# A change to a kernel

A Trainium2 kernel in raw Bass. Each change is traced through the code before it is run; then its result is given, and at the end why.

## The inputs

From the reference program:

~~~python
D_MODEL = 1024
BATCH = 1
SEQ = 2048
DEPTH = 2
BLOCK = 128
MLA_HEADS = 6
MLA_Q_RANK = 192
MLA_KV_RANK = 128
MLA_NOPE = 64
MLA_ROPE = 32
MLA_V = 64
DIFF_HEADS = 4
DIFF_QK = 32
DIFF_V = 64
SWA_HEADS = 6
SWA_KV_HEADS = 2
SWA_DIM = 64
WINDOW = 128
W_MLA = MLA_HEADS * MLA_V
W_DIFF = DIFF_HEADS * DIFF_V
W_SWA = SWA_HEADS * SWA_DIM
D_MIX = W_MLA + W_DIFF + W_SWA
IN_SIZES = (MLA_Q_RANK, MLA_KV_RANK, MLA_ROPE,
            DIFF_HEADS * 2 * DIFF_QK, DIFF_HEADS * 2 * DIFF_QK, W_DIFF,
            W_SWA, SWA_KV_HEADS * SWA_DIM, SWA_KV_HEADS * SWA_DIM,
            D_MIX)
D_IN = sum(IN_SIZES)
REL_BUCKETS = 32
REL_MAX_DIST = 128
BIAS_HEADS = DIFF_HEADS + SWA_HEADS
ROPE_THETA = 10000.0
DEEPNORM_ALPHA = (2 * DEPTH) ** 0.25
DEEPNORM_BETA = (8 * DEPTH) ** -0.25
kernel_name = "hymba_style_mla_diff_swa_encoder"
_drawn_inputs = setup_inputs
def setup_inputs(seed: int = 0) -> dict:
    key = jax.random.key(seed)
    ks = jax.random.split(key, 14)
    f32 = jnp.float32
    nrm = lambda k, shape, sc: jax.random.normal(k, shape, f32) * sc
    return {
        "x": nrm(ks[0], (BATCH, SEQ, D_MODEL), 1.0),
        "w_in": nrm(ks[1], (DEPTH, D_MODEL, D_IN), D_MODEL ** -0.5),
        "mla_q_norm": 1.0 + nrm(ks[2], (DEPTH, MLA_Q_RANK), 0.02),
        "mla_kv_norm": 1.0 + nrm(ks[3], (DEPTH, MLA_KV_RANK), 0.02),
        "mla_w_uq": nrm(ks[4], (DEPTH, MLA_Q_RANK, MLA_HEADS * (MLA_NOPE + MLA_ROPE)), MLA_Q_RANK ** -0.5),
        "mla_w_ukv": nrm(ks[5], (DEPTH, MLA_KV_RANK, MLA_HEADS * (MLA_NOPE + MLA_V)), MLA_KV_RANK ** -0.5),
        "diff_lambda": nrm(ks[6], (DEPTH, 4, DIFF_QK), 0.1),
        "diff_subln": 1.0 + nrm(ks[7], (DEPTH, DIFF_V), 0.02),
        "swa_sink": nrm(ks[8], (DEPTH, SWA_HEADS), 0.5),
        "rel_bias": nrm(ks[9], (REL_BUCKETS, BIAS_HEADS), 0.3),
        "w_out": nrm(ks[10], (DEPTH, D_MIX, D_MODEL), DEEPNORM_BETA * D_MIX ** -0.5),
        "ln_g": 1.0 + nrm(ks[11], (DEPTH, D_MODEL), 0.02),
        "ln_b": nrm(ks[12], (DEPTH, D_MODEL), 0.02),
    }
def setup_inputs(seed=0):
    import zlib
    import numpy as np
    out = dict(_drawn_inputs(seed))
    spreads = {}
    factors = {'mla_q_norm': 8.0,
     'mla_kv_norm': 8.0,
     'mla_w_uq': 3.834,
     'mla_w_ukv': 3.647,
     'diff_lambda': 8.0,
     'diff_subln': 8.0,
     'swa_sink': 64.0,
     'rel_bias': 4.791}
    for name, (base, spread) in spreads.items():
        noise = np.random.default_rng([zlib.crc32(name.encode()), seed]).standard_normal(out[name].shape)
        drawn = base * np.exp(spread * noise) if base else spread * noise
        out[name] = __import__('jax').numpy.asarray(drawn.astype(out[name].dtype))
    for name, factor in factors.items():
        out[name] = (out[name] * factor).astype(out[name].dtype)
    return out
~~~

## The kernel

This version passes the check below. Parts that the changes do not touch are left out, as marked.

~~~python
import math
from contextlib import ExitStack
import numpy as np
import concourse.bass as bass
from concourse import mybir
ALU = mybir.AluOpType
ACT = mybir.ActivationFunctionType
F32 = mybir.dt.float32
F32R = mybir.dt.float32r
AX = mybir.AxisListType
ds = bass.ds
DEPTH = 2
SEQ = 2048
D = 1024
P = 128
KD = D // P
NB = SEQ // P
CH = 512
NCH = SEQ // CH
MLA_HEADS, Q_RANK, KV_RANK, NOPE, ROPE, DV = 6, 192, 128, 64, 32, 64
DIFF_HEADS, DIFF_QK = 4, 32
SWA_HEADS, SWA_KV, SWA_DIM, WINDOW = 6, 2, 64, 128
GRP = SWA_HEADS // SWA_KV
D_MIX = (MLA_HEADS + DIFF_HEADS + SWA_HEADS) * DV
REL_BUCKETS, REL_MAX_DIST = 32, 128
# ... lines 26 to 39 left out
O_ROWS, SUMS = 4, 4
def lam_init(layer):
    return 0.8 - 0.6 * math.exp(-0.3 * layer)
def build(nc, x, w_in, w_lat, w_val, q_norm, kv_norm, w_uq, w_uk, w_uv, lam_vecs, subln, sink, rel_bias,
# ... lines 44 to 60 left out
    with ExitStack() as top:
        ident = top.enter_context(nc.sbuf_tensor("ident", [P, P], F32))
        ident_r = top.enter_context(nc.sbuf_tensor("ident_r", [P, P], F32R))
        ones = top.enter_context(nc.sbuf_tensor("ones", [P, P], F32))
        psum = top.enter_context(nc.psum_tensor("psum", [P, 8, 512], F32))
# ... lines 66 to 87 left out
    def sem(n):
        used.append(nc.alloc_semaphore(f"{name}_{n}"))
        return used[-1]
# ... lines 91 to 97 left out
def carried(shared, layer, ahead):
    nc = shared[0]
    sb = lambda n, shape, dt=F32: ahead.enter_context(nc.sbuf_tensor(f"carry{layer}_{n}", shape, dt))
    GROUP = 3 * P
# ... lines 102 to 160 left out
def input_projection(shared, layer, carry, c_ident, x, w_in, w_lat, w_val, q_norm, kv_norm, w_uq, w_uk, w_uv, c_rope, c_rope_tok,
                     raw_d, split_d, mq_d, mk_d, kr_d, v_d):
    nc, top, ident, ident_r, ones, psum = shared
    ctx, sb, sem, two = stage(shared, f"in{layer}")
    GROUP = 3 * P
    HALF, HB = SEQ // 2, NB // 2
# ... lines 167 to 169 left out
    QW, KW = MLA_HEADS * (NOPE + 2 * ROPE), MLA_HEADS * DV
    WSLOTS, SLOTS = 2, 3
    XT, LAT, VAL, CT, USE = 0, 2, 3, 4, 5
# ... lines 173 to 202 left out
    slot_of, stored_before, totals_ = {}, {}, [0] * SLOTS
    for n, (job, stores) in enumerate(order):
        slot_of[job], stored_before[job] = n % SLOTS, totals_[n % SLOTS]
# ... lines 206 to 220 left out
    with ctx:
# ... lines 222 to 244 left out
        GROUPS = [(wl_hi, wl_lo, w_lat, 0, 0), (wl_hi, wl_lo, w_lat, 1, 1), (wv_hi, wv_lo, w_val, 0, 2),
# ... lines 246 to 292 left out
        with nc.Block() as block:
# ... lines 294 to 468 left out
            def _(pe):
# ... lines 470 to 485 left out
                def latent(c, part):
                    pe.wait_ge(c_lo_ready, 4 * (c + 1))
                    for n in USE_PARTS[part]:
# ... lines 489 to 493 left out
                        if kind == "value":
                            for i, (p, w) in enumerate(((0, ukv_hi), (1, ukv_hi), (0, ukv_lo))):
                                last = nc.tensor.matmul(use_bank(u)[:, 0:KW], c_turned[:, p, 2, at * P:(at + 1) * P],
                                                        w[:, 1, :], start=(i == 0), stop=(i == 2))
                        else:
# ... lines 499 to 504 left out
                            for i, (w, p, (wb, cb, rows)) in enumerate(terms):
                                last = nc.tensor.matmul(use_bank(u), w[0:rows, wb, col:col + P], c_turned[0:rows, p, cb, :],
                                                        start=(i == 0), stop=(i == len(terms) - 1))
                        last.then_inc(use_psum, 1)
                def tile(g):
                    t, s = g % N_TILES, g % WSLOTS
                    pe.wait_ge(w_lo_ready, g + 1)
                    old = g - ring(g)
# ... lines 513 to 521 left out
                    for ch in range(2):
                        for k in range(KD):
                            for n, (w, xt) in enumerate(((w_hi, x_hi), (w_hi, x_lo), (w_lo, x_hi))):
                                last = nc.tensor.matmul(psum[:, tile_slot(g) + ch, :], w[:, s, k, :],
# ... lines 526 to 547 left out
                for hf in range(2):
                    for b in range(hf * HB, (hf + 1) * HB):
# ... lines 550 to 579 left out
                        for a in range(3):
                            last = nc.tensor.transpose(psum[:, CT, a * P:(a + 1) * P], c_tok[:, b % 2, a * P:(a + 1) * P],
# ... lines 582 to 598 left out
            def _(act):
# ... lines 600 to 605 left out
                def latent(c, part):
                    def high(kind, n):
# ... lines 608 to 610 left out
                        if kind == "turn":
# ... lines 612 to 614 left out
                            src = rot_a[rows, :]
                        else:
                            u = c * NU + use_at[kind, n]
                            act.wait_ge(use_psum, u + 1)
                            src = use_bank(u)
# ... lines 620 to 641 left out
                def group(n):
                    hi, lo, src, part, piece = GROUPS[n]
# ... lines 644 to 709 left out
            def _(dve):
# ... lines 711 to 715 left out
                def latent(c):
# ... lines 717 to 735 left out
                    first, second = slice(0, 2 * ROPE), slice(2 * ROPE, P)
# ... lines 737 to 740 left out
                def group(n):
                    hi, lo, src, part, piece = GROUPS[n]
# ... lines 743 to 835 left out
def latent_attention(shared, layer, tables, carry, lam_vecs, split_d, band_d, side_d, block_d,
                     mq_d, mk_d, kr_d, v_d, o_d):
    nc, top, ident, ident_r, ones, psum = shared
    ctx, sb, sem, two = stage(shared, f"mla{layer}")
    K, H = NOPE + ROPE, MLA_HEADS
    HALF = SEQ // 2
    UNITS, STEPS = 2 * H, 2 * H * NB
    QB = HALF // P
    LEAD, LAG, RING = 4, 2, 6
    S0, A0, PV, AUX = 0, 4, 6, 7
    Z_AT, M_AT, T_AT = 5, NB - LEAD + 1, 8
    DRAIN = Z_AT + 1
    LAST, PIECES = UNITS - 1, 8
    carry, carry_sems = carry
    o_out, q_rest, k_rest, row_max, neg_max, m_rows = (
        carry[n] for n in ("o_out", "q_rest", "k_rest", "row_max", "neg_max", "m_rows"))
    o_stored = [carry_sems[f"o_stored{b}"] for b in range(2)]
    swept, maxed, negated, m_turned, m_copied = (
        carry_sems[n] for n in ("swept", "maxed", "negated", "m_turned", "m_copied"))
    with ctx:
        q_a, k_a, q_b, k_b = ([carry[n], sb(n, [P, SEQ], F32R)] for n in ("q_a", "k_a", "q_b", "k_b"))
        v_op = sb("v_op", [P, 2, NB, DV])
        probs = sb("probs", [P, RING, HALF])
        sum_pool = sb("sum_pool", [P, 2, HALF])
        o_raw = sb("o_raw", [P, 2, CH])
        v_loaded = two("v_loaded")
        a_loaded, s_loaded, m_loaded = ([carry_sems[n], sem(f"{n}1")] for n in ("a_loaded", "s_loaded", "m_loaded"))
        scored, exped, pool_added, pv_done, pv_copied, z_psum, o_ready = (
            sem(n) for n in ("scored", "exped", "pool_added", "pv_done", "pv_copied", "z_psum", "o_ready"))
        inverted, dve_added = sem("inverted"), sem("dve_added")
# ... lines 866 to 894 left out
        with nc.Block() as block:
            @block.sync
            def _(sp):
# ... lines 898 to 905 left out
                def store(u):
                    h, c = u // 2, u % 2
                    sp.wait_ge(o_ready, PIECES * (u + 1))
                    dst = o_d[h * DV:(h + 1) * DV, c * HALF:(c + 1) * HALF].rearrange("d (a n) -> a d n", n=CH)
# ... lines 910 to 957 left out
            def _(pe):
# ... lines 959 to 989 left out
                def rest(s):
# ... lines 991 to 997 left out
                    for a in range(2):
                        rows = slice(a * NOPE, a * NOPE + ROPE + 1)
                        last = nc.tensor.matmul(psum[:, S0 + 2 * (s % 2) + a, :], k_rest[rows, kb * P:(kb + 1) * P],
                                                q_rest[rows, h % 2, c, :], start=False, stop=True)
                    last.then_inc(scored, 1)
                def product(s):
                    u, kb = s // NB, s % NB
                    b = u // 2 % 2
                    if kb == 0:
                        pe.wait_ge(v_loaded[b], 16 * (u // 4 + 1))
                        if u >= 1:
                            pe.wait_ge(pv_copied, u)
                    pe.wait_ge(exped, s + 1)
                    for a in range(2):
                        last = nc.tensor.matmul(psum[a * DV:(a + 1) * DV, PV, :], v_op[:, b, kb, :],
                                                probs[:, s % RING, a * CH:(a + 1) * CH],
                                                start=(kb == 0), stop=(kb == NB - 1))
                    last.then_inc(pv_done, 1)
                def total(u):
# ... lines 1017 to 1019 left out
                    if u >= 1:
                        pe.wait_ge(o_ready, PIECES * u)
                    if u + 1 < UNITS:
                        pe.wait_ge(m_copied, u + 2)
                    for a in range(2):
                        last = nc.tensor.matmul(psum[a * DV:(a + 1) * DV, AUX, :], ones[:, 0:DV],
                                                sum_pool[:, u % 2, a * CH:(a + 1) * CH], start=True, stop=True)
                    last.then_inc(z_psum, 1)
                for s in range(STEPS + DRAIN):
                    u, kb = s // NB, s % NB
                    if s < STEPS:
                        scores(s)
                        if tables and s == T_AT:
                            pe.wait_ge(t_loaded, 16 * 9)
                            pe.wait_ge(m_copied, 1)
                            nc.tensor.matmul(psum[0:BIAS_HEADS, AUX, 0:REL_W], table[:, :], onehot[:, :], start=True,
                                             stop=True).then_inc(rel_psum, 1)
                        if kb == M_AT and u + 1 < UNITS:
# ... lines 1038 to 1050 left out
            def _(act):
                def shift(u):
                    act.wait_ge(m_turned, u + 1)
                    nc.scalar.activation(m_rows[:, u % 2, :], psum[0:QB, AUX, 0:P], ACT.Copy).then_inc(m_copied, 1)
# ... lines 1055 to 1061 left out
                def raw_out(u):
                    act.wait_ge(pv_done, NB * (u + 1))
                    if u >= 2:
                        act.wait_ge(o_ready, PIECES * (u - 1))
                    nc.scalar.activation(o_raw[:, u % 2, :], psum[:, PV, :], ACT.Copy).then_inc(pv_copied, 1)
                for s in range(STEPS + LAG + 1):
# ... lines 1068 to 1070 left out
                    if s < STEPS:
                        act.wait_ge(scored, s + 1)
                        if s >= RING:
                            old = s - RING
                            act.wait_ge(pv_done, old + 1)
                            act.wait_ge(pool_added, added_with(old))
                            if old // NB == LAST:
                                act.wait_ge(dve_added, max(old % NB, 1))
                        nc.scalar.activation(probs[:, s % RING, :].rearrange("p (a n) -> p a n", n=CH),
                                             psum[:, S0 + 2 * (s % 2):S0 + 2 * (s % 2) + 2, :], ACT.Exp, scale=MLA_SCALE
                                             ).then_inc(exped, 1)
                    if kb == M_AT and u + 1 < UNITS:
                        shift(u + 1)
                    if tables and s == T_AT:
                        act.wait_ge(rel_psum, 1)
                        nc.scalar.activation(by_rel[:, :], psum[0:BIAS_HEADS, AUX, 0:REL_W], ACT.Copy, scale=scales[:, 0:1]
                                             ).then_inc(rel_ready, 1)
                    if tables and NB <= s < NB + 4 * DIFF_HEADS + 4 and s % 2 == 0:
                        n = (s - NB) // 2
                        h, at = n // 2, n % 2 * HALF
                        src, dst = (side_b[:, h, :], side_d[h]) if h < DIFF_HEADS else (blocks[:, :], block_d)
# ... lines 1092 to 1094 left out
                        nc.scalar.activation(side[:, n % 2, :].rearrange("p (b n) -> p b n", n=P),
                                             src[:, n % 2 * QB:(n % 2 + 1) * QB].unsqueeze(2).broadcast_to([32, QB, P]),
                                             ACT.Copy).then_inc(side_ready, 1)
                        act.wait_ge(side_ready, n + 1)
                        act.dma_start(dst[:, at:at + HALF], side[:, n % 2, :].bitcast(F32)).then_inc(side_stored[n % 2], 16)
            @block.gpsimd
            def _(pool):
                done = 0
                for u in range(UNITS):
                    mine = slice(0, CH if u == LAST else HALF)
                    acc = sum_pool[:, u % 2, mine]
                    if u >= 2:
                        pool.wait_ge(z_psum, u - 1)
                    for n, kb in enumerate(range(1, NB)):
                        s = u * NB + kb
                        pool.wait_ge(exped, s + 1)
                        start = probs[:, u * NB % RING, mine] if n == 0 else acc
                        if n:
                            pool.wait_ge(pool_added, done)
                        nc.gpsimd.tensor_tensor(acc, start, probs[:, s % RING, mine], ALU.add).then_inc(pool_added, 1)
                        done += 1
                        if tables and u == 2 and n % 2 == 0 and n // 2 < SWA_HEADS:
                            h = DIFF_HEADS + n // 2
                            pool.wait_ge(toeplitz, 16 * BIAS_HEADS)
                            nc.gpsimd.tensor_tensor(tiles[:, h, :], tiles[:, h, :], window[:, :], ALU.add
# ... lines 1120 to 1126 left out
            def _(dve):
# ... lines 1128 to 1138 left out
                def divide(u, piece):
                    at = slice(piece * CH // PIECES, (piece + 1) * CH // PIECES)
                    if piece == 0:
                        dve.wait_ge(z_psum, u + 1)
                        dve.wait_ge(pv_copied, u + 1)
                        if u >= 2:
                            dve.wait_ge(o_stored[u % 2], 32 * (u // 2))
                    nc.vector.reciprocal(psum[:, AUX, at], psum[:, AUX, at]).then_inc(inverted, 1)
# ... lines 1147 to 1152 stand in the diff
                    dve.wait_ge(exped, s + 1)
                    start = acc
                    if kb == 1:
                        dve.wait_ge(z_psum, LAST - 1)
                        start = probs[:, LAST * NB % RING, CH:HALF]
                    else:
                        dve.wait_ge(dve_added, kb - 1)
                    nc.vector.tensor_tensor(acc, start, probs[:, s % RING, CH:HALF], ALU.add).then_inc(dve_added, 1)
                for s in range(STEPS + DRAIN + 2):
                    u, kb = s // NB, s % NB
                    if s < STEPS and kb == M_AT and u + 1 < UNITS:
                        negate(u + 1)
                    if s + NB + LEAD < STEPS:
                        for g in range(2):
                            maximum(2 * (s + NB + LEAD) + g)
# ... lines 1168 to 1175 stand in the diff
                            nc.vector.tensor_scalar(far_acc[:, h, :], sides[:, 0, :], far[:, 0, h:h + 1], None, ALU.mult
                                                    ).then_inc(chain, 1)
                            dve.wait_ge(chain, 2 * h + 1)
                            nc.vector.scalar_tensor_tensor(far_acc[:, h, :], sides[:, 1, :], far[:, 1, h:h + 1],
                                                           far_acc[:, h, :], ALU.mult, ALU.add).then_inc(chain, 1)
# ... lines 1181 to 1183 left out
                        nc.vector.tensor_scalar(far_acc[:, :, :], far_acc[:, :, :], rows[:, 0:1], None, ALU.mult
                                                ).then_inc(chain, 1)
                        dve.wait_ge(chain, 2 * DIFF_HEADS + 2)
                        nc.vector.scalar_tensor_tensor(side_b[:, :, :], far_hi[:, :, :], rows[:, 1:2], far_acc[:, :, :],
                                                       ALU.mult, ALU.add).then_inc(by_block, 1)
# ... lines 1189 to 1191 left out
                    if u == LAST and kb:
                        add_last(kb)
def diff_attention(shared, layer, carry, split_d, v_d, band_d, side_d, block_d, o_d, totals):
    nc, top, ident, ident_r, ones, psum = shared
    ctx, sb, sem, two = stage(shared, f"diff{layer}")
    H = DIFF_HEADS
# ... lines 1198 to 1206 stand in the diff
    with ctx:
        q_op = [carry["q_op"], carry["q_odd"]]
        k_op = [carry["k_op"], carry["k_odd"]]
        v_op = [carry["v_op"], sb("v_op", [P, NB, DV])]
        probs = sb("probs", [P, DEEP, SEQ])
        probs1 = sb("probs1", [P, DEEP1, SEQ])
        turned = sb("turned", [P, 2, NB, 2 * P])
        o_head = sb("o_head", [DV, 2, SEQ])
# ... lines 1215 to 1220 left out
        row_sum = sb("row_sum", [P, 2, 2, 2])
        inv1 = sb("inv1", [P, 2])
        ratio = sb("ratio", [P, 2])
        loaded, v_loaded = [carry_sems["loaded"], sem("loaded1")], [carry_sems["v_loaded"], sem("v_loaded1")]
        o_stored = two("o_stored")
# ... lines 1226 to 1235 stand in the diff
            def _(sp):
                def load(h):
                    b = h % 2
                    load_diff_head(sp, h, q_op[b], k_op[b], v_op[b], band[b], loaded[b], v_loaded[b], split_d, v_d,
                                   band_d, side_d, block_d)
                def store(h):
                    b, row = h % 2, (MLA_HEADS + h) * DV
                    sp.wait_ge(o_ready, (h + 1) * (NB // 2))
                    sp.dma_start(o_d[row:row + DV, :], o_head[:, b, :]).then_inc(o_stored[b], 16)
                load(1)
                for h in range(H):
# ... lines 1247 to 1249 left out
                    if h == H - 2:
                        for part in range(2):
                            rows = slice((T_SK - T_DQ) * P, (T_SK - T_DQ) * P + SWA_KV * SWA_DIM)
                            src = split_d[part, rows, :].rearrange("(g d) n -> d g n", d=SWA_DIM)
                            if part == 0:
                                for r in range(2):
                                    sp.dma_start(carry["keys"][r * SWA_DIM:(r + 1) * SWA_DIM].bitcast(F32), src
                                                 ).then_inc(carry_sems["keys_loaded"], 16)
                            else:
                                sp.dma_start(carry["keys_lo"][0:SWA_DIM].bitcast(F32), src
# ... lines 1260 to 1264 left out
                for b in range(2):
                    sp.wait_ge(carry_sems[f"o_stored{b}"], 16 * 2 * MLA_HEADS)
                    sp.wait_ge(o_stored[b], 16 * H // 2)
            def band_pieces(qb):
                lo_, hi_ = max(qb - 1, 0) * P, min(qb + 2, NB) * P
                cuts = [lo_] + [c for c in range(CH, SEQ, CH) if lo_ < c < hi_] + [hi_]
                return [(a, z, a - (qb - 1) * P) for a, z in zip(cuts, cuts[1:])]
            @block.tensor
            def _(pe):
                def scores(n, m, half):
                    h, qb = n // NB, n % NB
                    b, at = h % 2, slice(qb * P, (qb + 1) * P)
                    if qb == 0 and m == 0 and half == 0:
# ... lines 1278 to 1285 stand in the diff
                        mine = [p for p in pieces if p[0] // CH == 2 * half + c]
                        last = nc.tensor.matmul(dst[:, c, :], q_op[b][:, m, at],
                                                k_op[b][:, m, (2 * half + c) * CH:(2 * half + c + 1) * CH],
                                                start=True, stop=not mine)
                    for part in range(2):
                        for a, z, off in pieces:
                            c = a // CH - 2 * half
                            last = nc.tensor.matmul(dst[:, c, a % CH:a % CH + z - a], ident_r[:, :],
                                                    band[b][:, part, off:off + z - a], start=False, stop=(part == 1))
                    last.then_inc(scored, 1)
# ... lines 1296 to 1307 stand in the diff
                    g = (n - 4) // 2
                    if not 0 <= g < GROUPS:
                        return
# ... lines 1311 to 1317 stand in the diff
                                                turned[:, g % 2, kb, :], start=(kb < 2), stop=(kb >= NB - 2))
                    if chunk == 3:
                        last.then_inc(pv_done, 1)
                for n in range(UNITS + DRAIN + 2):
                    on = n < UNITS
                    if on:
# ... lines 1324 to 1329 left out
                    if on:
                        scores(n, 1, 0)
                    turns(n - LAG, 1)
                    if on:
                        scores(n, 1, 1)
                    products(n, 1)
# ... lines 1336 to 1342 stand in the diff
                    act.wait_ge(shifted, 2 * n + m + 1)
                    if m == 0 and n >= DEEP:
                        act.wait_ge(turn_done, 4 * (n - DEEP + 1))
                    if m == 1 and n >= DEEP1:
                        act.wait_ge(mixed, 2 * (n - DEEP1 + 1))
                    dst = probs[:, n % DEEP, :] if m == 0 else probs1[:, n % DEEP1, :]
                    if m == 0 and n >= 2:
                        act.wait_ge(summed, n - 1)
                    for half in range(2):
                        nc.scalar.activation(dst[:, half * HALF:(half + 1) * HALF].rearrange("p (a n) -> p a n", n=CH),
                                             banks(n, m, half), ACT.Exp, bias=shift[:, n % 2, m:m + 1], scale=DIFF_SCALE,
# ... lines 1354 to 1360 stand in the diff
                        return
                    act.wait_ge(turn_done, 4 * n + c + 1)
# ... lines 1363 to 1369 stand in the diff
                    act.wait_ge(pv_done, g + 1)
                    if g >= 2:
                        act.wait_ge(o_ready, g - 1)
                    nc.scalar.activation(odd[:, g % 2, :], psum[DV:P, PV, 0:2 * P], ACT.Copy).then_inc(odd_out, 1)
                act.wait_ge(dots_ready, 1)
                nc.scalar.activation(dots[:, 2:4], dots[:, 0:2], ACT.Exp).then_inc(dots_exp, 1)
                for n in range(UNITS + DRAIN + 2):
                    on = n < UNITS
# ... lines 1378 to 1381 left out
                    if 1 <= n <= UNITS:
                        scale(n - 1)
                    if n % 2:
                        odd_half((n - 5) // 2)
                    if on:
                        exp(n, 1)
            @block.gpsimd
# ... lines 1389 to 1408 stand in the diff
                def maximum(n, m, half):
                    dve.wait_ge(scored, 4 * n + 2 * m + half + 1)
                    nc.vector.tensor_reduce(row_max[:, n % 2, m, half:half + 1], banks(n, m, half), AX.XY, ALU.max
                                            ).then_inc(maxed, 1)
                def to_shift(n, m):
                    dve.wait_ge(maxed, 4 * n + 2 * m + 2)
                    if n >= 2:
                        dve.wait_ge(exped, 4 * (n - 2) + 2 * m + 2)
                    nc.vector.tensor_scalar(shift[:, n % 2, m:m + 1], row_max[:, n % 2, m, 0:1],
                                            row_max[:, n % 2, m, 1:2], -DIFF_SCALE, ALU.max, ALU.mult
                                            ).then_inc(shifted, 1)
                def ratios(n):
                    if not 0 <= n < UNITS:
                        return
                    h, qb = n // NB, n % NB
                    dve.wait_ge(exped, 4 * (n + 1))
                    nc.vector.tensor_reduce(totals[:, :, qb, h], row_sum[:, n % 2, :, :], AX.X, ALU.add
                                            ).then_inc(summed, 1)
                    dve.wait_ge(summed, n + 1)
                    nc.vector.reciprocal(inv1[:, n % 2:n % 2 + 1], totals[:, 1, qb, h:h + 1]).then_inc(inverted, 1)
                    dve.wait_ge(inverted, n + 1)
                    if n >= 2:
                        dve.wait_ge(times_ratio, 2 * (n - 1))
                    nc.vector.tensor_scalar(ratio[:, n % 2:n % 2 + 1], inv1[:, n % 2:n % 2 + 1],
                                            totals[:, 0, qb, h:h + 1], dots[:, 0:1], ALU.mult, ALU.mult
                                            ).then_inc(ratio_ready, 1)
                def copy(n, c):
                    if not 0 <= n < UNITS:
                        return
                    dve.wait_ge(turn_done, 4 * n + c + 1)
# ... lines 1439 to 1445 stand in the diff
                    h, at = g // (NB // 2), g % (NB // 2) * 2 * P
                    dve.wait_ge(odd_out, g + 1)
                    if at == 0 and h >= 2:
                        dve.wait_ge(o_stored[h % 2], 16 * (h // 2))
                    nc.vector.tensor_tensor(o_head[:, h % 2, at:at + 2 * P], psum[0:DV, PV, 0:2 * P],
                                            odd[:, g % 2, :], ALU.add).then_inc(o_ready, 1)
                dve.wait_ge(lam_loaded, 16)
                for a in range(2):
                    nc.vector.tensor_tensor(prod[:, a, :], vecs[:, 2 * a, :], vecs[:, 2 * a + 1, :], ALU.mult
                                            ).then_inc(lam_chain, 1)
                dve.wait_ge(lam_chain, 2)
                nc.vector.tensor_reduce(dots[:, 0:2], prod[:, :, :], AX.X, ALU.add).then_inc(dots_ready, 1)
# ... lines 1458 to 1460 left out
                nc.vector.tensor_scalar(dots[:, 0:1], dots[:, 1:2], -lam_init(layer), None, ALU.add
                                        ).then_inc(lam_chain, 1)
                dve.wait_ge(lam_chain, 4)
                for n in range(UNITS + DRAIN + 2):
                    on = n < UNITS
# ... lines 1466 to 1468 left out
                        maximum(n, 0, 1)
                        to_shift(n, 0)
                    copy(n - LAG, 0)
                    ratios(n - 1)
                    if on:
# ... lines 1474 to 1479 stand in the diff
    nc = shared[0]
    CO = 2 * P
    NT = DIFF_HEADS * DV // P
    sb = lambda n, shape, dt=F32: ahead.enter_context(nc.sbuf_tensor(f"early{layer}_{n}", shape, dt))
    early = {n: carry[0][n] for n in ("queries", "keys", "keys_lo", "w_hi", "w_lo", "z_hi", "o_in")}
# ... lines 1485 to 1492 left out
    names = ["w_loaded", "g_loaded", "o_loaded", "consts"] + [f"o_stored{b}" for b in range(O_ROWS)]
# ... lines 1494 to 1499 left out
def window_attention(shared, layer, early, sink, split_d, v_d, band_f_d, raw_d, w_out, subln, c_pairs, o_d):
    nc, top, ident, ident_r, ones, psum = shared
    ctx, sb, sem, two = stage(shared, f"win{layer}")
# ... lines 1503 to 1505 left out
    H = SWA_HEADS
    DEEP, ROWS = 3, O_ROWS
    CO = 2 * P
# ... lines 1509 to 1513 left out
    o_stored = [shared_sems[f"o_stored{b}"] for b in range(ROWS)]
    with ctx:
# ... lines 1516 to 1519 left out
        probs = sb("probs", [P, DEEP, H, 3 * P])
# ... lines 1521 to 1527 left out
        q_loaded = [shared_sems["q_loaded"]] + [sem(f"q_loaded{c}") for c in range(1, NCH)]
        v_loaded = [sem(f"v_loaded{c}") for c in range(NCH)]
        consts, negated, scored, topped, exped, gapped, sink_exped = (
            sem(n) for n in ("consts", "negated", "scored", "topped", "exped", "gapped", "sink_exped"))
        denoms, inverted, scaled, turn_done, pv_done, o_ready = (
            sem(n) for n in ("denoms", "inverted", "scaled", "turn_done", "pv_done", "o_ready"))
        copied = [sem(f"{n}_copied") for n in ("act", "dve")]
        w_cast, w_cut, part_gated, part_hi, sq_ready = (
            sem(n) for n in ("w_cast", "w_cut", "part_gated", "part_hi", "sq_ready"))
# ... lines 1537 to 1549 left out
        with nc.Block() as block:
            @block.sync
            def _(sp):
# ... lines 1553 to 1555 left out
                for c in range(NCH):
# ... lines 1557 to 1561 left out
                    if c:
                        for part in range(2):
                            src = split_d[part, SQ0:SQ0 + H * SWA_DIM, at].rearrange("(h d) n -> d h n", d=SWA_DIM)
                            sp.dma_start(queries[part * SWA_DIM:(part + 1) * SWA_DIM, c - 1].bitcast(F32), src
# ... lines 1566 to 1572 left out
                for qb in range(NB):
                    sp.wait_ge(o_ready, qb + 1)
                    at = slice(qb * P, (qb + 1) * P)
                    for g in range(SWA_KV):
                        row = O0 + g * GRP * DV
                        sp.dma_start(o_d[row:row + GRP * DV, at].rearrange("(h d) n -> d h n", d=DV),
                                     o_rows[g * DV:(g + 1) * DV, qb % ROWS]).then_inc(o_stored[qb % ROWS], 16)
                    if qb == 3:
                        for b in range(2):
                            sp.wait_ge(o_stored[b], 16 * SWA_KV)
                        sp.dma_start(o_in[:, :, :], o_d[:, 0:CO].rearrange("(k p) n -> p k n", p=P)).then_inc(o_loaded, 16)
            @block.gpsimd
            def _(pool):
                for qb in range(NB):
                    pool.wait_ge(inverted, qb + 1)
                    for h in range(H):
                        w = width(qb) * P
                        row = probs[:, qb % DEEP, h, 0:w]
                        nc.gpsimd.tensor_tensor(row, row, inv[:, qb % 2, h:h + 1].broadcast_to([P, w]), ALU.mult
                                                ).then_inc(scaled, 1)
            @block.tensor
            def _(pe):
                def scores(qb, h):
# ... lines 1596 to 1600 left out
                    if u >= RING:
                        pe.wait_ge(exped, u - RING + 1)
                    dst = psum[:, u % RING, 0:w]
                    nc.tensor.matmul(dst, q_op(h, qb), k_op[:, h // GRP, keys], start=True, stop=False)
                    nc.tensor.matmul(dst, q_op(h, qb), k_lo[:, h // GRP, keys], start=False, stop=True
                                     ).then_inc(scored, 1)
                def turns(qb, i):
# ... lines 1608 to 1610 left out
                    if n >= 2:
                        pe.wait_ge(copied[n % 2], n // 2)
                    for r in range(GRP):
                        last = nc.tensor.transpose(psum[:, TURN0 + n % 2, r * P:(r + 1) * P],
                                                   probs[:, qb % DEEP, g * GRP + r, k * P:(k + 1) * P], ident[:, :])
                    last.then_inc(turn_done, 1)
                def pv(qb):
# ... lines 1618 to 1624 left out
                    for k in range(a, z):
                        for g in range(SWA_KV):
                            last = nc.tensor.matmul(psum[g * DV:(g + 1) * DV, PV, 0:GRP * P], v_op[:, g, k, :],
# ... lines 1628 to 1649 left out
            def _(act):
# ... lines 1651 to 1661 left out
                def copy(qb, i):
                    n, dst, src = copy_args(qb, i)
# ... lines 1664 to 1696 left out
            def _(dve):
# ... lines 1698 to 1717 left out
                def copy(qb, i):
                    n, dst, src = copy_args(qb, i)
# ... lines 1720 to 1763 left out
def output_projection(shared, layer, early, x, raw_d, o_d, totals, ln_g, ln_b, dst):
    nc, top, ident, ident_r, ones, psum = shared
    ctx, sb, sem, two = stage(shared, f"out{layer}")
    CO = 2 * P
# ... lines 1768 to 1771 left out
    MS, RT = 6, 7
    early, shared_sems = early
    w_hi, w_lo, z_hi, pairs, gain = (early[n] for n in ("w_hi", "w_lo", "z_hi", "pairs", "gain"))
    o_stored = [shared_sems[f"o_stored{b}"] for b in range(O_ROWS)]
    with ctx:
# ... lines 1777 to 1801 left out
        with nc.Block() as block:
# ... lines 1803 to 1840 left out
            def _(pe):
                def squares(c):
# ... lines 1843 to 1845 left out
                    for t in range(TB):
                        for j in range(NT):
                            at = (t * NT + j) * 2
                            last = nc.tensor.matmul(psum[:, MS, at:at + 2], sq[c % 2][:, j, t * P:(t + 1) * P],
                                                    pairs[:, DV - 1:DV + 1], start=True, stop=True)
                    last.then_inc(sq_psum, 1)
                def turn(c):
# ... lines 1853 to 1855 left out
                    for t in range(TB):
                        for j in range(NT):
                            at = (t * NT + j) * 2
                            last = nc.tensor.transpose(psum[:, RT, j * CO + t * P:j * CO + (t + 1) * P],
# ... lines 1860 to 1862 left out
                def project(n):
# ... lines 1864 to 1871 left out
                    for i, k in enumerate(ORDER):
# ... lines 1873 to 1876 left out
                        for m, (zt, w) in enumerate(((z_hi[:, c % 2], w_hi), (z_hi[:, c % 2], w_lo), (z_lo[:, c % 2], w_hi))):
                            for f in range(D // CH):
                                last = nc.tensor.matmul(psum[:, 2 * (n % 3) + f, :], zt[:, k, at],
# ... lines 1880 to 2020 left out
def t5_buckets():
    rel = np.arange(-(2 * P - 1), 2 * P)
    half = REL_BUCKETS // 2
# ... lines 2024 to 2102 left out
~~~

## The check

Each version is built for the chip and then run in the instruction-level simulator with its race detector on. The run must end, and the outputs must be finite and agree with the reference within bounds. A version can fail by a data race, a semaphore race, a deadlock, NaN or inf, wrong values, a read of memory that it has not written, or a refusal by the build. The simulator fills memory that was never written with NaN and refuses most reads of bytes that still belong to an earlier tile.

## Change 1, to the kernel above

~~~diff
--- before.py
+++ after.py
@@ -1147,6 +1147,14 @@
                     dve.wait_ge(inverted, PIECES * u + piece + 1)
                     nc.vector.tensor_tensor(o_out[:, u % 2, at], o_raw[:, u % 2, at], psum[:, AUX, at], ALU.mult
                                             ).then_inc(o_ready, 1)
+                def divide_last():
+                    dve.wait_ge(z_psum, UNITS)
+                    dve.wait_ge(pv_copied, UNITS)
+                    dve.wait_ge(o_stored[LAST % 2], 32 * (LAST // 2))
+                    nc.vector.reciprocal(psum[:, AUX, :], psum[:, AUX, :]).then_inc(inverted, 1)
+                    dve.wait_ge(inverted, PIECES * LAST + 1)
+                    nc.vector.tensor_tensor(o_out[:, LAST % 2, :], o_raw[:, LAST % 2, :], psum[:, AUX, :], ALU.mult
+                                            ).then_inc(o_ready, PIECES)
                 def add_last(kb):
                     acc = sum_pool[:, LAST % 2, CH:HALF]
                     s = LAST * NB + kb
@@ -1168,8 +1176,11 @@
                             if Z_AT < kb <= Z_AT + PIECES // 2 and u >= 1:
                                 divide(u - 1, 2 * (kb - Z_AT - 1) + g)
                     elif kb == Z_AT + 1:
-                        for n in range(PIECES):
-                            divide(u - 1, n)
+                        if u == UNITS:
+                            divide_last()
+                        else:
+                            for n in range(PIECES):
+                                divide(u - 1, n)
                     if tables and s == T_AT + 1:
                         dve.wait_ge(t_loaded, 16 * 9)
                         for h in range(DIFF_HEADS):
@@ -1198,9 +1209,11 @@
     UNITS, GROUPS = H * NB, H * NB // 2
     HALF = SEQ // 2
     SLOTS, TURN, PV = 3, 6, 7
+    FILL = 2 * (SLOTS + 1)
     DEEP, DEEP1 = 4, 3
     LAG = 2
     DRAIN = 4
+    LATE = UNITS - 2
     LOADS = 16 * 14
     carry, carry_sems = carry
     vecs, lam_loaded = carry["vecs"], carry_sems["lam_loaded"]
@@ -1226,10 +1239,17 @@
         lam_chain, dots_ready, dots_exp = (sem(n) for n in ("lam_chain", "dots_ready", "dots_exp"))
         scored, maxed, shifted, exped, summed, inverted, ratio_ready = (
             sem(n) for n in ("scored", "maxed", "shifted", "exped", "summed", "inverted", "ratio_ready"))
-        act_scaled, times_ratio, mixed, turn_done, copied, pv_done, odd_out, o_ready = (
-            sem(n) for n in ("act_scaled", "times_ratio", "mixed", "turn_done", "copied", "pv_done", "odd_out", "o_ready"))
+        act_scaled, times_ratio, mixed, turn_done, pv_done, odd_out, o_ready = (
+            sem(n) for n in ("act_scaled", "times_ratio", "mixed", "turn_done", "pv_done", "odd_out", "o_ready"))
+        dve_copied, act_copied, dve_mixed = sem("dve_copied"), sem("act_copied"), sem("dve_mixed")
+        def copies(n, c):
+            return (act_copied if c % 2 else dve_copied), 2 * n + c // 2 + 1
+        def turn_bank(n, c):
+            return 0 if n >= LATE and c % 2 else TURN
+        def slot_of(i):
+            return i % (SLOTS + 1) if i < FILL else (i - FILL) % SLOTS
         def banks(n, m, half):
-            slot = (4 * n + 2 * m + half) % SLOTS
+            slot = slot_of(4 * n + 2 * m + half)
             return psum[:, 2 * slot:2 * slot + 2, :]
         with nc.Block() as block:
             @block.sync
@@ -1278,8 +1298,9 @@
                         pe.wait_ge(loaded[b], LOADS * (h // 2 + 1))
                         pe.wait_ge(v_loaded[b], 32 * (h // 2 + 1))
                     i = 4 * n + 2 * m + half
-                    if i >= SLOTS:
-                        pe.wait_ge(exped, i - SLOTS + 1)
+                    old = max((j for j in range(i) if slot_of(j) == slot_of(i)), default=-1)
+                    if old >= 0:
+                        pe.wait_ge(exped, old + 1)
                     dst = banks(n, m, half)
                     pieces = [p for p in band_pieces(qb) if p[0] // CH // 2 == half]
                     for c in range(2):
@@ -1296,12 +1317,24 @@
                 def turns(n, c):
                     if not 0 <= n < UNITS:
                         return
-                    pe.wait_ge(mixed, 2 * n + c // 2 + 1)
-                    if n or c:
-                        pe.wait_ge(copied, 4 * n + c)
+                    if n < LATE:
+                        pe.wait_ge(mixed, 2 * n + c // 2 + 1)
+                    elif c < 2:
+                        pe.wait_ge(dve_mixed, n - LATE + 1)
+                    else:
+                        pe.wait_ge(mixed, 2 * LATE + n - LATE + 1)
+                    if n < LATE or c == 0:
+                        if n or c:
+                            pe.wait_ge(*copies(n - (c == 0), (c - 1) % 4))
+                        else:
+                            pe.wait_ge(exped, FILL)
+                    elif (n, c) == (LATE, 1):
+                        pe.wait_ge(exped, 4 * UNITS)
+                    else:
+                        pe.wait_ge(*copies(n - (c < 2), (c - 2) % 4))
                     for k in range(4):
                         kb = 4 * c + k
-                        last = nc.tensor.transpose(psum[:, TURN, k * P:(k + 1) * P],
+                        last = nc.tensor.transpose(psum[:, turn_bank(n, c), k * P:(k + 1) * P],
                                                    probs[:, n % DEEP, kb * P:(kb + 1) * P], ident[:, :])
                     last.then_inc(turn_done, 1)
                 def products(n, place):
@@ -1311,7 +1344,7 @@
                     b, chunk = g // (NB // 2) % 2, 2 * ((n - 4) % 2) + place
                     if chunk == 0 and g >= 1:
                         pe.wait_ge(o_ready, g)
-                    pe.wait_ge(copied, 4 * (2 * g + 1) + chunk + 1)
+                    pe.wait_ge(*copies(2 * g + 1, chunk))
                     for kb in range(4 * chunk, 4 * chunk + 4):
                         e = kb % 2
                         last = nc.tensor.matmul(psum[e * DV:(e + 1) * DV, PV, 0:2 * P], v_op[b][:, kb, :],
@@ -1336,7 +1369,7 @@
                     turns(n - LAG, 2)
             def copy_args(n, c):
                 dst = turned[:, n // 2 % 2, 4 * c:4 * c + 4, n % 2 * P:(n % 2 + 1) * P]
-                return dst, psum[:, TURN, :].rearrange("p (k n) -> p k n", n=P)
+                return dst, psum[:, turn_bank(n, c), :].rearrange("p (k n) -> p k n", n=P)
             @block.scalar
             def _(act):
                 def exp(n, m):
@@ -1354,7 +1387,8 @@
                                              accum_out=row_sum[:, n % 2, m, half:half + 1]).then_inc(exped, 1)
                 def scale(n):
                     act.wait_ge(ratio_ready, n + 1)
-                    first = probs1[:, n % DEEP1, 0:CH]
+                    at = 0 if n < LATE else HALF
+                    first = probs1[:, n % DEEP1, at:at + CH]
                     nc.scalar.activation(first, first, ACT.Copy, scale=ratio[:, n % 2:n % 2 + 1]).then_inc(act_scaled, 1)
                 def copy(n, c):
                     if not 0 <= n < UNITS:
@@ -1363,7 +1397,7 @@
                     if n >= 4:
                         act.wait_ge(pv_done, n // 2 - 1)
                     dst, src = copy_args(n, c)
-                    nc.scalar.activation(dst, src, ACT.Copy).then_inc(copied, 1)
+                    nc.scalar.activation(dst, src, ACT.Copy).then_inc(act_copied, 1)
                 def odd_half(g):
                     if not 0 <= g < GROUPS:
                         return
@@ -1389,20 +1423,25 @@
             def _(pool):
                 for n in range(UNITS):
                     pool.wait_ge(ratio_ready, n + 1)
-                    second, third = probs1[:, n % DEEP1, CH:HALF], probs1[:, n % DEEP1, HALF:SEQ]
+                    at = 0 if n < LATE else HALF
+                    done = 2 * n if n < LATE else LATE + n
+                    second = probs1[:, n % DEEP1, at + CH:at + HALF]
                     nc.gpsimd.tensor_tensor(second, second, ratio[:, n % 2:n % 2 + 1].broadcast_to([P, HALF - CH]),
                                             ALU.mult).then_inc(times_ratio, 1)
                     pool.wait_ge(act_scaled, n + 1)
-                    pool.wait_ge(times_ratio, 2 * n + 1)
-                    nc.gpsimd.tensor_tensor(probs[:, n % DEEP, 0:HALF], probs[:, n % DEEP, 0:HALF],
-                                            probs1[:, n % DEEP1, 0:HALF], ALU.add).then_inc(mixed, 1)
+                    pool.wait_ge(times_ratio, done + 1)
+                    nc.gpsimd.tensor_tensor(probs[:, n % DEEP, at:at + HALF], probs[:, n % DEEP, at:at + HALF],
+                                            probs1[:, n % DEEP1, at:at + HALF], ALU.add).then_inc(mixed, 1)
+                    if n >= LATE:
+                        continue
+                    third = probs1[:, n % DEEP1, HALF:SEQ]
                     nc.gpsimd.tensor_tensor(third, third, ratio[:, n % 2:n % 2 + 1].broadcast_to([P, HALF]), ALU.mult
                                             ).then_inc(times_ratio, 1)
-                    pool.wait_ge(times_ratio, 2 * n + 2)
+                    pool.wait_ge(times_ratio, done + 2)
                     nc.gpsimd.tensor_tensor(probs[:, n % DEEP, HALF:SEQ], probs[:, n % DEEP, HALF:SEQ], third, ALU.add
                                             ).then_inc(mixed, 1)
                 pool.wait_ge(o_ready, (H - 1) * (NB // 2))
-                pool.wait_ge(mixed, 2 * UNITS)
+                pool.wait_ge(mixed, LATE + UNITS)
                 nc.gpsimd.memset(carry["keys_lo"][SWA_DIM:P].bitcast(F32), 0.0).then_inc(carry_sems["zeroed"], 1)
             @block.vector
             def _(dve):
@@ -1439,7 +1478,14 @@
                     if n >= 4:
                         dve.wait_ge(pv_done, n // 2 - 1)
                     dst, src = copy_args(n, c)
-                    nc.vector.tensor_copy(dst, src).then_inc(copied, 1)
+                    nc.vector.tensor_copy(dst, src).then_inc(dve_copied, 1)
+                def mix(n):
+                    if not LATE <= n < UNITS:
+                        return
+                    dve.wait_ge(ratio_ready, n + 1)
+                    nc.vector.scalar_tensor_tensor(probs[:, n % DEEP, 0:HALF], probs1[:, n % DEEP1, 0:HALF],
+                                                   ratio[:, n % 2:n % 2 + 1], probs[:, n % DEEP, 0:HALF],
+                                                   ALU.mult, ALU.add).then_inc(dve_mixed, 1)
                 def output(g):
                     if not 0 <= g < GROUPS:
                         return
@@ -1474,6 +1520,7 @@
                         maximum(n, 1, 0)
                         maximum(n, 1, 1)
                         to_shift(n, 1)
+                    mix(n - 1)
                     if n % 2:
                         output((n - 5) // 2)
 def early_output(shared, layer, carry, ahead):
~~~

### Trace

**1. The diff, hunk by hunk.**
- `divide_last` (latent stage, DVE): one reciprocal and one multiply over all of PSUM bank 7 (AUX). `inverted` rises by 1 and `o_ready` by PIECES = 8.
- The drain call picks `divide_last` when `u == UNITS`.
- Diff stage constants: FILL = 8 and LATE = 62, with UNITS = 64.
- Semaphores: `copied` becomes `dve_copied` and `act_copied`; `dve_mixed` is new. `turn_bank` and `slot_of` select PSUM banks.
- `scores`: the wait before reusing a slot now comes from `slot_of`.
- `turns`: new waits for probabilities and for banks, and a bank that depends on (n, c).
- `products`, `copy_args` and both `copy` functions: new names.
- `scale` and the Pool loop: units 62 and 63 treat only the upper half. DVE `mix` treats the lower half.

**2. `divide_last`.** The DVE loop runs to s = 199. At s = 198, u = 12 and kb = 6 = Z_AT + 1, so it runs once. At s = 182, u = 11, the `else` runs the eight pieces of unit 10. Before the call `inverted` is 8·11 = 88; the wait asks 89, which its own reciprocal supplies. The waits `z_psum` 12, `pv_copied` 12 and `o_stored[1]` 160 equal those of `divide(11, 0)`. `o_ready` goes from 88 to 96, and `store(11)` asks 96. The overview page of the Trainium skill says compute semaphores increment by 1, and this multiply adds 8. Whether the builder refuses that is not shown by any printed line. It remains a doubt, not a finding.

**3. Four slots at the start.** i = 0..7 take slots 0,1,2,3,0,1,2,3, and i = 8, 9, 10 take 0, 1, 2. Slot 3 is banks 6 and 7, which are TURN and PV. i = 4 has old = 0 and waits `exped` 1. i = 7 waits 4. i = 8 has old = 4 and waits 5. i = 11 has old = 8 and waits 9. i = 255 has slot 247 % 3 = 1, so old = 252 and it waits 253. Each reuse follows the exp of the former holder, and that exp follows DVE's maximum through `shifted`.

Can a transpose overwrite bank 6 while scores 7 are still being read? `turns(0, 0)` has `pe.wait_ge(exped, FILL)`, that is 8, so i = 7 is finished. The first product, at n = 4, comes later on PE, which covers bank 7 as well.

**4. Copy counters.** `copies(n, c)` gives 2n + c//2 + 1 on ACT for odd c and on DVE for even c. Some of the calls stand in left-out lines; `copy(n - LAG, 0)` is printed on DVE. For n = 10: c = 0 waits `act_copied` 20, c = 1 `dve_copied` 21, c = 2 `act_copied` 21, c = 3 `dve_copied` 22. Each is the copy of the immediately preceding transpose, and with a single bank that is the right one.

**5. Units 62 and 63, the mixing.** Pool's `done` is 124 for n = 62 and 125 for n = 63, so its waits are 125 and 126, each met by its own multiply. `mixed` ends at 124 + 2 = 126 = LATE + UNITS, as the wait before the memset asks. `turns(62, 2)` asks `mixed` 125 and `turns(63, 2)` asks 126. `turns(62, 0)` asks `dve_mixed` 1 and `turns(63, 0)` asks 2.

DVE's `mix` takes columns 0:1024; ACT takes 1024:1536 and Pool 1536:2048 and then 1024:2048. These are disjoint from `mix`. All its operands are SBUF on 128 partitions, and the scalar is a [P, 1] column written before `ratio_ready`. Nothing is wrong in the mixing.

**6. Units 62 and 63, the banks.** `return 0 if n >= LATE and c % 2 else TURN` gives the sequence:
- (62,0) bank 6, (62,1) bank 0, (62,2) bank 6, (62,3) bank 0.
- (63,0) bank 6, (63,1) bank 0, (63,2) bank 6, (63,3) bank 0.

The bank waits are:
- (62,0): c == 0, `copies(61, 3)`, `act_copied` 124, the former bank 6 user. Right.
- (62,1): `exped` 256, all scores out of bank 0. Right.
- (62,2): `copies(62, 0)`, `dve_copied` 125. Right.
- (62,3): `copies(62, 1)`, `act_copied` 125. Right.
- (63,0): `if n < LATE or c == 0:` holds, so `copies(62, 3)`, `act_copied` 126. The former user of bank 6 is (62,2), copied by DVE as `dve_copied` 126.
- (63,1): `copies(62, 3)`, bank 0. Right.
- (63,2) and (63,3): `copies(63, 0)` and `copies(63, 1)`. Right.

Only (63,0) waits for the copy of the other bank.

**7. Does another wait order (63,0) behind DVE's copy(62,2)?**
- `dve_mixed` 2 comes from `mix(63)`, in DVE's iteration n = 64, which also holds the printed `copy(62, 0)`. Copy(62,2) has no place after `copy(n - LAG, 0)` in that iteration: the printed tail is `ratios`, the maxima, `mix` and `output`. Before it, that copy would wait on `turn_done` 251 while PE's (62,2) needs `dve_copied` 125 from `copy(62, 0)`, and everything would stop. It therefore belongs to the left-out head of iteration 65, after `mix(63)`.
- ACT's copy(62,3) waits `turn_done` 252 and `pv_done` 30. Neither is raised by DVE's copy. PE's (62,3) waits only `act_copied` 125 and `mixed` 125.
- Products at n = 64 and 65 have g = 30 and wait on copies of unit 61, at most `dve_copied` 124. The `o_ready` 31 wait stands at n = 66, after (63,0).

The first wait that implies `dve_copied` 126 is (63,2), which asks 127, and it comes too late.

**8. What follows.** PE's transposes for (63,0) write bank 6, all 128 partitions, while DVE's `tensor_copy` for (62,2) may still read it. The PSUM page says two engines on one bank and quadrant at once collide, and that the hardware does not arbitrate. PE's program order places (63,0) after (62,3), but says nothing of a DVE read. The missing edge does not depend on timing, so a race detector that follows semaphores should see it even if the DVE copy happens to finish first.

**9. Weighing.** The start-up slots, the mixing and the latent tail hold by the printed counts. The increment by 8 is a lesser doubt about the build. The missing order between DVE's copy(62,2) and PE's `turns(63, 0)` on bank 6 exists on every schedule. The forecast is a data race in PSUM.

Verdict before the run: it fails with a data race (chance of passing: 8 in 100).

### Result

The version failed with a data race.

~~~text
PsumBankConflict: PSUM bank conflict (core 0): PE WRITE(psum) and the earlier DVE READ(psum) both use PSUM bank 6, partitions 0-31, and nothing orders them: the earlier instruction is DVE instruction #1533 and engine PE is only synchronized with DVE instructions through #1532.
Prior Instruction I-17073 : DVE TensorCopy wait:S[diff0_pv_done]>=30 out=[dt.float32@diff0_turned_set+6144:[[8192, 128], [256, 4], [1, 128]]] in=[dt.float32@psum_set+3072:[[4096, 128], [1, 512]]]  update:S[diff0_dve_copied]++1
Current Instruction I-13560 :  PE Matmult wait:S[diff0_act_copied]>=126 out=[dt.float32@psum_set+3072:[[4096, 128], [1, 128]]] in=[dt.float32@ident_set:[[128, 128], [1, 128]], dt.float32@diff0_probs_set+6144:[[8192, 128], [1, 128]]] start_tensor_calc=True stop_tensor_calc=True is_transpose=True tile_size=(128, 128) tile_position=(0, 0) 
~~~

## Trying a fix

Step 6 found this at (63,0). PE's I-13560 carries that entry's `diff0_act_copied` >= 126, while DVE's I-17073 is the bank 6 copy of (62,2). PE knows DVE only through #1532. The repair must wait for `dve_copied` 126; the `else` formula gives it.

~~~diff
--- before.py
+++ after.py
@@ -1324,5 +1324,5 @@
                     else:
                         pe.wait_ge(mixed, 2 * LATE + n - LATE + 1)
-                    if n < LATE or c == 0:
+                    if n < LATE or (n, c) == (LATE, 0):
                         if n or c:
                             pe.wait_ge(*copies(n - (c == 0), (c - 1) % 4))
~~~

With n = 63 and c = 0 the last branch asks `copies(62, 2)`, so `dve_copied` 126; (62,0) keeps `act_copied` 124 and (63,1) still waits for bank 0. DVE's copy needs only `turn_done` 251 and `pv_done` 30, so no cycle is expected if it stands before `copy(63, 0)`, as is likely. A later fault in left-out lines or in the hand-over to the window stage could still show, but the printed counts hold. Chance of passing: 88 in 100.

The patched version passed the check.

The run confirms that `dve_copied` 126 orders (63,0) after the bank 6 copy and that no cycle arises; the patched version was not run on a chip. It cures the fault without surplus order: the wait for ACT's copy of bank 0 is dropped at (63,0) and stays at (63,1), which had it already and where bank 0 is rewritten. The two-bank alternation stays whole. The forecast's place for the DVE copy, before `copy(63, 0)`, was a guess at left-out lines, marked as likely. No other printed place needs mending.

## Why change 1 failed

The deciding rule is from the PSUM page of the Trainium skill: two engines on one bank and quadrant at once collide, and the hardware does not arbitrate. So a write must be ordered after another engine's earlier read of the same bank and quadrant. Before the change the single `copied` counter did this: all chunks shared one bank, and the wait for 4·63 = 252 covered every earlier copy on both engines. A chip could raise the error or give DVE wrong data when the DVE copy is late; how often is not run.

The trace in hindsight. The trace had the right cause, and steps 6 and 7 decided it.

Step 7 placed the copy of (62,2) after `mix(63)` although its call is in left-out lines, deducing it from the printed tail and from the deadlock that would otherwise follow. The numbers #1532 and #1533 fit that order.

The doubt in step 2, `o_ready` rising by PIECES = 8, is settled for the build and the simulator: the patched version keeps that line. The overview page says compute semaphores increment by 1; on a chip this is not run.

The four slots, the mixing and `divide_last` also stand in the patched version, which passed as a whole; no run tested them alone.

To carry over. When a change turns one PSUM bank into two used alternately, write out the bank sequence across the unit boundary and check that each write is ordered after the last read of that same bank, by its own wait or by a chain of waits. A wait for the copy of the preceding transpose may no longer give this.
